# A change to a kernel

A Trainium2 kernel in raw Bass. Each change is traced through the code before it is run; then its result is given, and at the end why.

## The inputs

From the reference program:

~~~python
D_MODEL = 1024
BATCH = 1
SEQ = 512
DEPTH = 1
N_META = 16
HEAD_DIM = 64
SB_HEADS = D_MODEL // (2 * HEAD_DIM)
RW_HEADS = D_MODEL // (2 * HEAD_DIM)
SB_WIDTH = SB_HEADS * HEAD_DIM
RW_WIDTH = RW_HEADS * HEAD_DIM
DECAY_LORA = 64
AAA_LORA = 64
GATE_LORA = 128
RW_SHIFT_WIDTH = 3 * RW_WIDTH + DECAY_LORA + AAA_LORA + GATE_LORA
P_IN = 3 * SB_WIDTH + RW_SHIFT_WIDTH + 2 * D_MODEL
D_FF = -(-8 * D_MODEL // (3 * 256)) * 256
Q_BLOCK = 128
RMS_EPS = 1e-6
GN_EPS = 64e-5
kernel_name = 'hybrid_stickbreak_rwkv7_block'
_drawn_inputs = setup_inputs
def setup_inputs(seed: int = 0) -> dict:
    key = jax.random.key(seed)
    ks = jax.random.split(key, 26)
    nrm = lambda k, shape, s: jax.random.normal(k, shape, jnp.float32) * s
    L = DEPTH
    return {
        'x': nrm(ks[0], (BATCH, SEQ, D_MODEL), 1.0),
        'meta_tokens': nrm(ks[1], (N_META, D_MODEL), 1.0),
        'norm_mix_pre': 1.0 + nrm(ks[2], (L, D_MODEL), 0.05),
        'norm_mix_post': 1.0 + nrm(ks[3], (L, D_MODEL), 0.05),
        'w_in': nrm(ks[4], (L, D_MODEL, P_IN), D_MODEL ** -0.5),
        'rw_shift_mu': jax.random.uniform(ks[5], (L, RW_SHIFT_WIDTH), jnp.float32),
        'rw_decay_up': nrm(ks[6], (L, DECAY_LORA, RW_WIDTH), 0.5 * DECAY_LORA ** -0.5),
        'rw_decay_base': jax.random.uniform(ks[7], (L, RW_WIDTH), jnp.float32, -6.0, -1.0),
        'rw_aaa_up': nrm(ks[8], (L, AAA_LORA, RW_WIDTH), AAA_LORA ** -0.5),
        'rw_aaa_base': nrm(ks[9], (L, RW_WIDTH), 0.1),
        'rw_gate_up': nrm(ks[10], (L, GATE_LORA, RW_WIDTH), GATE_LORA ** -0.5),
        'rw_k_k': 0.85 + nrm(ks[11], (L, RW_WIDTH), 0.1),
        'rw_k_a': 1.0 + nrm(ks[12], (L, RW_WIDTH), 0.1),
        'rw_r_k': nrm(ks[13], (L, RW_HEADS, HEAD_DIM), 0.1),
        'rw_ln_gain': 1.0 + nrm(ks[14], (L, RW_WIDTH), 0.05),
        'rw_ln_bias': nrm(ks[15], (L, RW_WIDTH), 0.02),
        'w_branch_sb': nrm(ks[16], (L, SB_WIDTH, D_MODEL), SB_WIDTH ** -0.5),
        'w_branch_rw': nrm(ks[17], (L, RW_WIDTH, D_MODEL), RW_WIDTH ** -0.5),
        'w_out': nrm(ks[18], (L, D_MODEL, D_MODEL), D_MODEL ** -0.5),
        'norm_ffn_pre': 1.0 + nrm(ks[19], (L, D_MODEL), 0.05),
        'norm_ffn_post': 1.0 + nrm(ks[20], (L, D_MODEL), 0.05),
        'w_ffn_gate': nrm(ks[21], (L, D_MODEL, D_FF), D_MODEL ** -0.5),
        'w_ffn_up': nrm(ks[22], (L, D_MODEL, D_FF), D_MODEL ** -0.5),
        'w_ffn_down': nrm(ks[23], (L, D_FF, D_MODEL), D_FF ** -0.5),
    }
def setup_inputs(seed=0):
    import zlib
    import numpy as np
    out = dict(_drawn_inputs(seed))
    spreads = {}
    factors = {'rw_decay_up': 5.002, 'rw_aaa_base': 2.815, 'rw_ln_bias': 5.548}
    for name, (base, spread) in spreads.items():
        noise = np.random.default_rng([zlib.crc32(name.encode()), seed]).standard_normal(out[name].shape)
        drawn = base * np.exp(spread * noise) if base else spread * noise
        out[name] = __import__('jax').numpy.asarray(drawn.astype(out[name].dtype))
    for name, factor in factors.items():
        out[name] = (out[name] * factor).astype(out[name].dtype)
    return out
~~~

## The kernel

This version passes the check below. Parts that the changes do not touch are left out, as marked.

~~~python
from contextlib import ExitStack
import concourse.bass as bass
from concourse import mybir
F32 = mybir.dt.float32
F32R = mybir.dt.float32r
U8 = mybir.dt.uint8
ALU = mybir.AluOpType
ACT = mybir.ActivationFunctionType
P = 128
D = 1024
SEQ = 512
META = 16
T = META + SEQ
HALF = T // 2
KT = D // P
HD = 64
PAIRS = 4
C = 64
PAD = C - META
NC_ = 1 + SEQ // C
TP = NC_ * C
# ... lines 22 to 32 left out
V_MU, V_DB, V_AB, V_KK, V_KA, V_RK, V_LG, V_LB = 0, 14, 18, 22, 26, 30, 34, 38
NVEC = 42
K_ID, K_TRI, K_CTRI, K_BLK, K_BDS, K_LE, K_RST = 0, 128, 256, 384, 512, 640, 704
# ... lines 36 to 38 left out
SPL = 2
# ... lines 40 to 45 left out
AHEAD = 3
MERGE = []
for _j in range(KT + AHEAD):
    if _j >= AHEAD:
        MERGE += [("branch", _j - AHEAD)]
# ... lines 51 to 53 left out
U_OUT = U_MIX + 3 * KT
U_FFN = U_OUT + KT
U_DOWN = U_FFN + 2 * FT
# ... lines 57 to 66 stand in the diff
             **{f"Y{_j}": ([f"Y{_j}"], [], [f"xt{_j}"], []) for _j in range(1, LEVELS)},
             **{f"R{_j}": ([f"R{_j}"], [f"x{_j}"], [], []) for _j in range(LEVELS - 1)}}
SEQ_ITEMS = {"K": ([], [], [], ["k0", "k1", "a0", "a1", "kh", "bh"]),
# ... lines 70 to 72 left out
             "SA": (["SA"], ["sa"], ["decay"], []),
             "S": (["OUT", "S"], ["out"], ["s"], [])}
ATT_ITEMS = {**{f"Q{_j}": ([f"Q{_j}"], [f"z{_j}"], [], [f"m{_j}"] if _j < 4 else []) for _j in range(5)},
# ... lines 76 to 78 left out
             "H1": ([], [], ["hi1", "lo1"], []), "H0": ([], [], ["hi0", "lo0"], []),
             **{f"C{_j}": ([f"C{_j}"], [], [f"s{_j}"], []) for _j in range(5)},
             "V1": ([], ["w1"], [], []), "V0": ([], ["w0", "wm"], [], []),
             "O": (["O"], ["o"], [], [])}
ITEMS = {"inv": INV_ITEMS, "seq": SEQ_ITEMS, "att": ATT_ITEMS}
# ... lines 84 to 90 stand in the diff
TAIL_FFN = ["silu", "act", "hi", "lo"]
TAIL_2 = [f"{s}{b}" for b in range(QB) for s in ("ms", "rec")] + \
         [f"{s}{b}" for b in range(QB) for s in ("z", "res")]
FFN_AT = len(TAIL_1)
LAST_AT = FFN_AT + FT * len(TAIL_FFN)
def after(steps, n, step):
    return n * len(steps) + steps.index(step) + 1
def mixing_order():
# ... lines 99 to 112 left out
    order = [("inv", 0, "B")]
# ... lines 114 to 135 left out
def build(nc, x, meta, w_in, w_sb, w_rw, w_out, w_g, w_u, w_d, decay_up, aaa_up, gate_up,
          vecs, g_mix_pre, g_mix_post, g_ffn_pre, g_ffn_post, kf, kb, out):
    with ExitStack() as ctx:
        def sem(name):
            return ctx.enter_context(nc.semaphore(name))
# ... lines 141 to 161 left out
        vcol = sb("vec_cols", [P, NVEC + 4])
# ... lines 163 to 167 left out
        blk = consts[:, K_BLK:K_BLK + P]
# ... lines 169 to 174 left out
        qT = sb("qT", [P, PAIRS, SEQ])
# ... lines 176 to 179 left out
        ar = sb("a_r", [P, 2, PAIRS, TP])
# ... lines 181 to 183 left out
        vv = sb("v_t", [P, PAIRS, TP])
        sg = sb("sig_xg", [P, T])
        bonus = sb("bonus", [P, PAIRS, SEQ])
# ... lines 187 to 196 left out
        twx = sb("tanh_xw_xa", [P, T])
        rp = [sb(f"r_pair{i}", [P, T]) for i in range(2)]
        kp = [sb(f"k_pair{i}", [P, T]) for i in range(2)]
        vst = [sb(f"v_stage{i}", [P, T]) for i in range(2)]
        sig_w = sb("sig_w", [P, T])
        csum = sb("csum", [P, T])
        csum_x = sb("csum_x", [P, T])
# ... lines 204 to 206 left out
        a_gate = sb("a_gate", [P, T])
        ksq = sb("k_sq", [P, T])
        rnorm = sb("r_norm", [P, T])
        kkn = sb("kk_n", [P, T])
        bneg = sb("b_neg", [P, T])
        kmod = sb("k_mod", [P, T])
        rkp = sb("rk_prod", [P, T])
        cursor[0] = max(cursor[0], norm_end)
        vrow = sb("vec_rows", [NVEC, P])
        lora = sb("lora", [P, 512])
# ... lines 217 to 244 left out
        sig_t = [sb(f"sig_t{i}", [P, SEQ]) for i in range(2 * AHEAD)]
        mrg_t = [sb(f"merge_t{i}", [P, SEQ]) for i in range(2)]
        mix_end = cursor[0]
        cursor[0] = kv_at
        osb_hi = sb("osb_hi", [P, PAIRS, SEQ], F32R)
        osb_lo = sb("osb_lo", [P, PAIRS, SEQ], F32R)
        cursor[0] = bk_at
        orw_hi = sb("orw_hi", [P, PAIRS, SEQ], F32R)
        orw_lo = sb("orw_lo", [P, PAIRS, SEQ], F32R)
# ... lines 254 to 258 left out
        yo = [sb(f"y_o{i}", [P, SEQ]) for i in range(2)]
# ... lines 260 to 270 left out
        psum = ctx.enter_context(nc.psum_tensor("psum", [P, 8, 512], F32))
        def bank(b, n=512):
            return psum[:, b, 0:n]
        def both(b):
            return psum[:, b:b + 2, 0:HALF]
        def halves(ap):
            return ap.rearrange("p (a b) -> p a b", a=2)
        def quads(b, n):
            return psum[:, b, 0:PAIRS * n].rearrange("p (q n) -> p q n", q=PAIRS)
# ... lines 280 to 289 left out
        w_used = sem("w_used")
# ... lines 291 to 301 left out
        sh_diff = sem("shift_diff")
        shifted = sem("shifted")
        lora_act = sem("lora_act")
# ... lines 305 to 314 stand in the diff
        mrg_dve = sem("merge_dve")
        mrg_hi = sem("merge_hi")
        tail_sq = sem("tail_sq")
# ... lines 318 to 351 left out
        def hi_unit(act, u):
            act.wait_ge(w_in_raw[u % RAW], landed(u))
            if u >= SPL:
                act.wait_ge(w_used, u - SPL + 1)
# ... lines 356 to 360 left out
        def products(u, w0, outs, xh, xl, kts, last=False):
            hi, lo = w_hi[u % SPL], w_lo[u % SPL]
            n = 0
            total = 3 * len(kts)
            for i, k in enumerate(kts):
                for w, xs in ((hi, xh), (hi, xl), (lo, xh)):
                    for o, (c0, c1) in outs:
                        mm = nc.tensor.matmul(o, w[:, (w0 + i) * P:(w0 + i + 1) * P], xs[:, k, c0:c1],
                                              start=(n == 0), stop=(n == total - 1))
                    n += 1
            return mm
        WIDTH = [SEQ - P * j for j in range(QB)] + [SEQ]
        OFF = [sum(WIDTH[:j]) for j in range(QB + 1)]
        KEYS = [(META + P * j, P) for j in range(QB)] + [(0, META)]
        PART = (slice(0, NS // 2), slice(NS // 2, NS))
        I0, I1 = (0, 2), (1, 3)
        S0, S1 = 4, 5
        CBANK, QBANK = 6, 7
        def cols(c):
# ... lines 380 to 385 stand in the diff
            sp.dma_start(xb[0][:], x[0:P, :]).then_inc(x_in[0], 16)
            sp.dma_start(g_row[:], g_mix_pre.to_broadcast([P, D])).then_inc(gain_in, 16)
            sp.dma_start(ident, kf[:, K_ID:K_ID + P]).then_inc(ident_in, 16)
# ... lines 389 to 393 left out
            for dst, src in ((masks_f[:], kb), (consts[:, K_TRI:NK], kf[:, K_TRI:NK]), (lora[0:64, :], decay_up),
                             (lora[64:P, :], aaa_up), (gup[:], gate_up)):
                sp.dma_start(dst, src).then_inc(const_in, 16)
            for u in range(2, U_FFN):
                if u == U_OUT + RAW:
                    sp.wait_ge(w_used, U_OUT)
                    for i, g in enumerate((g_mix_post, g_ffn_pre, g_ffn_post)):
# ... lines 401 to 421 left out
        def _(pool):
# ... lines 423 to 425 left out
            for t in stage:
                pool.wait_ge(n_x, 5)
                g.memset(t[:, 0:1], 0.0).then_inc(edge, 1)
# ... lines 429 to 434 stand in the diff
                pool.wait_ge(prep_dve, after(PREP_DVE, p, "kmod"))
# ... lines 436 to 444 stand in the diff
            g.memset(zs[0][:, OFF[4]:NS], 0.0).then_inc(mix_zero, 1)
            pool.wait_ge(w_used, N_IN)
            g.memset(zs[1][:, OFF[4]:NS], 0.0).then_inc(mix_zero, 1)
            pool.wait_ge(mix_zero, N_ZERO)
            steps = 0
            for kind, n, item in MIXING:
# ... lines 451 to 455 left out
                if (kind, item) == ("inv", "B"):
                    if c:
                        pool.wait_ge(mix_pe, upto(MIX_PE, "inv", c - 1, "A"))
                    for i in range(2):
                        g.tensor_copy(top(b_bd, i), bt[i * C:(i + 1) * C, :, cols(c)]).then_inc(mix_pool, 1)
                if (kind, item) == ("inv", "A"):
# ... lines 462 to 464 left out
                if (kind, item) == ("seq", "K"):
                    pcb = pc[:, :, c:c + 1].to_broadcast([P, PAIRS, C])
                    if c:
                        pool.wait_ge(mix_pe, upto(MIX_PE, "seq", c - 1, "Z"))
                    for src, dst in ((kt, k_bd), (ar[:, 0], a_bd)):
                        for i in range(2):
                            g.tensor_copy(top(dst, i), src[i * C:(i + 1) * C, :, cols(c)]).then_inc(mix_pool, 1)
                    pool.wait_ge(mix_pool, upto(MIX_POOL, "seq", c, "a1"))
                    g.tensor_tensor(kt[:, :, cols(c)], kt[:, :, cols(c)], pcb, ALU.mult).then_inc(mix_pool, 1)
                    g.tensor_tensor(bt[:, :, cols(c)], bt[:, :, cols(c)], pcb, ALU.mult).then_inc(mix_pool, 1)
                if kind == "att" and item[0] == "Q" and item != "Q4":
                    j = int(item[1])
                    pool.wait_ge(mix_act, upto(MIX_ACT, "att", h, f"z{j}"))
# ... lines 478 to 483 stand in the diff
            items = [("osb", 0)]
            for r in range(2):
                items += [("mean", r), ("unit", next(it)), ("var", r), ("unit", next(it)), ("gate", r),
                          ("unit", next(it))]
            return items + [("unit", i) for i in range(2 * AHEAD, len(MERGE))]
        LATE = late_items()
# ... lines 490 to 497 stand in the diff
        def _(act):
            s_ = nc.scalar
            def norm_hi(n, width, c0):
                for h in range(2):
                    act.wait_ge(n_tp, n + h + 1)
                    s_.activation(h_hi[:, 4 * h:4 * h + 4, c0:c0 + width], quads((n + h) % 4, width),
                                  ACT.Copy).then_inc(n_hi, 1)
            def square(i):
                b = BLOCKS[i]
                n = META if b == 4 else P
# ... lines 508 to 529 left out
            for u, (kind, f, p) in enumerate(ORDER):
                act.wait_ge(w_used, u + 1)
                if u == 0:
                    act.wait_ge(edge, 9)
                ps = both(2 * (u % 2))
                if kind in ("xwa", "xg", "r", "k", "v"):
                    if n_shift >= 3:
                        act.wait_ge(shifted, n_shift - 2)
                    s_.activation(halves(stage[n_shift % 3][:, 1:T + 1]), ps, ACT.Copy).then_inc(in_out, 1)
                    n_shift += 1
                elif kind == "sk":
                    s_.activation(halves(kT[:, p, :]), ps, ACT.Copy).then_inc(in_out, 1)
                elif kind == "sv":
                    if p >= 2:
                        act.wait_ge(v_tp, p - 1)
                    s_.activation(halves(vst[p % 2][:]), ps, ACT.Copy).then_inc(in_out, 1)
                else:
                    s_.activation(qT[:, p, :], bank(2 * (u % 2)), ACT.Copy, scale=HD ** -0.5).then_inc(in_out, 1)
                if u + 2 != U_MIX + 1:
                    hi_unit(act, u + 2)
                if u == 1:
                    act.wait_ge(shifted, 1)
                    s_.activation(twx[0:64, :], twx[0:64, :], ACT.Tanh).then_inc(lora_act, 1)
                if u == 2:
                    act.wait_ge(shifted, 2)
                    s_.activation(sg[:], sg[:], ACT.Sigmoid).then_inc(lora_act, 1)
                    act.wait_ge(vec_ok, 2)
                q, step = divmod(u - 5, 4)
# ... lines 558 to 579 stand in the diff
                    s_.activation(rnorm[:], rnorm[:], ACT.Sqrt).then_inc(prep_act, 1)
                if 19 <= u < 23:
                    act.wait_ge(v_tp, u - 18)
                    o = u - 19
                    s_.activation(vtok[:, :, P * o:P * o + P], quads(4, P), ACT.Copy).then_inc(v_out, 1)
                    s_.activation(vmeta[:, P * o:P * o + P], psum[0:META, 5, 0:P], ACT.Copy).then_inc(v_out, 1)
            act.wait_ge(mix_zero, N_ZERO)
            for kind, n, s in MIXING:
                c = h = n
                e = c % 2
                if kind == "inv" and s[0] in "RW":
                    act.wait_ge(mix_pe, upto(MIX_PE, "inv", c, s))
                    dst, bnk = (x_bd[e], I1[e]) if s[0] == "R" else (w_bd[e], I0[e])
                    s_.activation(dst[:], quads(bnk, P), ACT.Copy).then_inc(mix_act, 1)
                if kind == "seq":
                    for name, it, bnk, dst in (("T0", "F", S1, bh_bd), ("T1", "T", S0, kh_bd)):
                        if s == it:
                            act.wait_ge(mix_pe, upto(MIX_PE, "seq", c, name))
                            for i in range(2):
                                s_.activation(top(dst, i), quads(bnk, P)[0:C, :, i * C:(i + 1) * C],
# ... lines 600 to 710 left out
        def _(dve):
# ... lines 712 to 741 left out
            v_.tensor_scalar(vcol[:, NVEC:NVEC + PAIRS], vcol[:, V_KA:V_KA + PAIRS], -1.0, 1.0,
                             ALU.mult, ALU.add).then_inc(vec_ok, 1)
# ... lines 744 to 746 left out
            for u, (kind, f, p) in enumerate(ORDER):
                if kind in ("xwa", "xg", "r", "k", "v"):
                    st = stage[n_shift % 3]
                    dst = {"xwa": twx[:], "xg": sg[:], "r": rp[p % 2][:], "k": kp[p % 2][:],
                           "v": vv[:, p, PAD:TP]}[kind]
                    dve.wait_ge(in_out, u + 1)
                    if n_shift:
                        dve.wait_ge(shifted, n_shift)
                    v_.tensor_sub(diff[:], st[:, 0:T], st[:, 1:T + 1]).then_inc(sh_diff, 1)
                    dve.wait_ge(sh_diff, n_shift + 1)
                    if kind in ("r", "k") and p >= 2:
                        dve.wait_ge(prep_pool, after(PREP_POOL, p - 2, "r"))
                    mu = V_MU + f - RR
                    v_.scalar_tensor_tensor(dst, diff[:], vcol[:, mu:mu + 1], st[:, 1:T + 1],
                                            ALU.mult, ALU.add).then_inc(shifted, 1)
# ... lines 762 to 764 left out
                q, step = divmod(u - 5, 4)
                if q in range(PAIRS) and step == 0:
                    dve.wait_ge(prep_act, after(PREP_ACT, q, "sig"))
# ... lines 768 to 784 stand in the diff
                    v_.tensor_mul(ar[:, 0, q, PAD:TP], kkn[:], p_exc[:]).then_inc(prep_dve, 1)
                    v_.scalar_tensor_tensor(bneg[:], kkn[:], -1.0, a_gate[:], ALU.mult, ALU.mult).then_inc(prep_dve, 1)
                    dve.wait_ge(prep_dve, after(PREP_DVE, q, "bneg"))
# ... lines 788 to 794 stand in the diff
                    v_.tensor_mul(kmod[:], kmod[:], kp[q % 2][:]).then_inc(prep_dve, 1)
# ... lines 796 to 806 stand in the diff
            def pairs_of(ap):
                return ap.unsqueeze(1).to_broadcast([P, PAIRS, ap.shape[1]])
            def twice(ap):
                return ap.unsqueeze(2).to_broadcast([P, PAIRS, 2, C])
            def bd4(ap):
                return ap.rearrange("p q (h n) -> p q h n", h=2)
            def mask4(ap):
                return ap.rearrange("p (h n) -> p h n", h=2).unsqueeze(1).to_broadcast([P, PAIRS, 2, C])
            for kind, n, s in MIXING:
                c = h = n
                e = c % 2
                if kind == "inv" and s == "A":
                    dve.wait_ge(mix_pe, upto(MIX_PE, "inv", c, "A"))
                    ab, rb = quads(I0[e], P)[:, :, 0:C], quads(I0[e], P)[:, :, C:P]
                    v_.tensor_tensor(bd4(aab_bd[e]), twice(ab), mask4(bd_strict), ALU.mult).then_inc(mix_dve, 1)
                    dve.wait_ge(mix_pool, upto(MIX_POOL, "inv", c, "ixt"))
                    v_.copy_predicated(bd4(xt_bd[c % 3]), mask4(bytes_[:, 0:P]), twice(ab)).then_inc(mix_dve, 1)
                    v_.tensor_tensor(arb[c % 3][:], rb, pairs_of(st_le), ALU.mult).then_inc(mix_dve, 1)
                if kind == "inv" and s[0] == "Y":
                    dve.wait_ge(mix_pe, upto(MIX_PE, "inv", c, s))
                    m = int(s[1]) * P
                    v_.copy_predicated(xt_bd[c % 3][:], pairs_of(bytes_[:, m:m + P]), quads(I1[e], P)).then_inc(mix_dve, 1)
                if kind == "seq" and s == "F":
                    dve.wait_ge(mix_pe, upto(MIX_PE, "seq", c, "F"))
                    ak, rk = quads(S0, P)[:, :, 0:C], quads(S0, P)[:, :, C:P]
                    v_.tensor_tensor(bd4(aak_bd), twice(ak), mask4(bd_strict), ALU.mult).then_inc(mix_dve, 1)
                    v_.tensor_tensor(ark[:], rk, pairs_of(st_le), ALU.mult).then_inc(mix_dve, 1)
# ... lines 834 to 857 left out
                if kind == "att" and s[0] == "H":
# ... lines 859 to 861 left out
                    dve.wait_ge(mix_dve, upto(MIX_DVE, "att", h, f"hi{s[1]}"))
                    v_.tensor_sub(sp_lo[:, part], sp_[:, part], sp_hi[:, part].bitcast(F32)).then_inc(mix_dve, 1)
                if kind == "att" and s[0] == "C":
                    j = int(s[1])
                    rows = META if j == 4 else P
                    dve.wait_ge(mix_pe, upto(MIX_PE, "att", h, s))
                    d = zs[h % 2][0:rows, OFF[j]:OFF[j] + WIDTH[j]]
                    v_.tensor_tensor(d, d, psum[0:rows, CBANK, SEQ - WIDTH[j]:SEQ],
                                     ALU.subtract).then_inc(mix_dve, 1)
# ... lines 871 to 878 stand in the diff
                        y = y_of(2 * i + q)
                        v_.scalar_tensor_tensor(y, bank(4 + q), -1.0 / HD, y, ALU.mult, ALU.add).then_inc(post_dve, 1)
                if kind == "var":
                    for q in range(2):
                        dve.wait_ge(post_pe, after(POST_PE, i, f"var{q}"))
                        if i:
                            dve.wait_ge(post_act, after(POST_ACT, i - 1, f"sqrt{q}"))
                        v_.tensor_scalar(yvar[q][:], bank(6 + q), 1.0 / HD, GN_EPS, ALU.mult, ALU.add).then_inc(post_dve, 1)
                        dve.wait_ge(post_dve, after(POST_DVE, i, f"var{q}"))
                        v_.reciprocal(yrec[q][:], yvar[q][:]).then_inc(post_dve, 1)
                if kind == "gate":
                    for q in range(2):
                        p = 2 * i + q
                        y = y_of(p)
                        dve.wait_ge(post_act, after(POST_ACT, i, f"sqrt{q}"))
                        v_.tensor_mul(y, y, yrs[q][:]).then_inc(post_dve, 1)
# ... lines 895 to 907 stand in the diff
                    lo_unit(dve, u + 2)
                    if what == "branch":
                        n = 2 * j
                        dve.wait_ge(w_used, u + 1)
# ... lines 912 to 919 stand in the diff
                        v_.tensor_sub(mg_lo[:, j, :], mrg_t[0][:], mg_hi[:, j, :].bitcast(F32)).then_inc(mrg_dve, 1)
            for k in range(KT):
                lo_unit(dve, U_OUT + k + 2)
            def mean_square(at, steps, b, name, squares):
                dve.wait_ge(tail_sq, squares)
                v_.tensor_scalar(small[:, 8 + b:9 + b], small[:, b:b + 1], 1.0 / D, RMS_EPS,
                                 ALU.mult, ALU.add).then_inc(tail_dve, 1)
                dve.wait_ge(tail_dve, at + steps.index(f"ms{name}{b}") + 1)
                v_.reciprocal(small[:, 16 + b:17 + b], small[:, 8 + b:9 + b]).then_inc(tail_dve, 1)
            def add_normed(at, steps, b, row, roots):
                dve.wait_ge(tail_rs, roots)
                v_.scalar_tensor_tensor(ztok[b][:].rearrange("p (a n) -> p a n", a=2), psum[:, 2 * b:2 * b + 2, :],
                                        small[:, 24 + b:25 + b], grows[:, row, :].rearrange("p (a n) -> p a n", a=2),
                                        ALU.mult, ALU.mult).then_inc(tail_dve, 1)
# ... lines 934 to 978 left out
        def _(pe):
            t_ = nc.tensor
            def norm_transpose(n, src, width):
                for h in range(2):
                    if n + h >= 4:
                        pe.wait_ge(n_lo, n + h - 3)
                    for k in range(4):
                        f = (4 * h + k) * P
                        mm = t_.transpose(quads((n + h) % 4, width)[:, k, :], src[0:width, f:f + P],
                                          ident[0:width, 0:width])
                    mm.then_inc(n_tp, 1)
            pe.wait_ge(ident_in, 16)
            for i, b in enumerate(BLOCKS):
                pe.wait_ge(n_x, i + 1)
                norm_transpose(2 * i, xn[b][:, :], META if b == 4 else P)
            pe.wait_ge(vec_in, 16)
            t_.transpose(psum[:, 7, 0:NVEC], vrow[:], ident[0:NVEC, 0:NVEC]).then_inc(vec_tp, 1)
            pe.wait_ge(n_lo, 10)
            pe.wait_ge(vec_ok, 2)
            for u, (kind, f, p) in enumerate(ORDER):
# ... lines 999 to 1002 left out
                if kind == "sq":
                    outs = [(bank(b), (META, T))]
                else:
                    outs = [(bank(b, HALF), (0, HALF)), (bank(b + 1, HALF), (HALF, T))]
                products(u, 0, outs, h_hi, h_lo, range(KT)).then_inc(w_used, 1)
                q, step = divmod(u - 5, 4)
                hv = ((0, HALF), (HALF, T))
# ... lines 1010 to 1037 stand in the diff
                    pe.wait_ge(in_out, u)
                    if o == 0:
                        pe.wait_ge(prep_dve, after(PREP_DVE, PAIRS - 1, "max"))
                    else:
                        pe.wait_ge(v_out, 2 * o)
                    for b4 in range(QB):
                        t_.transpose(quads(4, P)[:, b4, :], vst[o % 2][:, META + P * b4:META + P * b4 + P], ident)
                    t_.transpose(psum[0:META, 5, 0:P], vst[o % 2][:, 0:META], ident).then_inc(v_tp, 1)
# ... lines 1046 to 1051 stand in the diff
                    for i, (w, m) in enumerate(terms):
                        mm = t_.matmul(outs[:, p, :], w(p), m(p), start=(i == 0), stop=(i == len(terms) - 1))
                return mm
# ... lines 1055 to 1058 left out
            for kind, n, s in MIXING:
# ... lines 1060 to 1062 left out
                a_and_r = lambda p: ar[:, :, p, cols(c)]
                if kind == "inv" and s == "A":
                    pe.wait_ge(mix_pool, upto(MIX_POOL, "inv", c, "b1"))
                    if c >= 2:
                        pe.wait_ge(mix_act, upto(MIX_ACT, "inv", c - 2, f"w{LAST}"))
                    pairs(quads(I0[e], P), [(whole(b_bd), a_and_r)]).then_inc(mix_pe, 1)
                if kind == "inv" and s[0] == "R":
                    pe.wait_ge(mix_dve, upto(MIX_DVE, "inv", c, f"xt{s[1]}"))
                    for p in range(PAIRS):
                        mm = t_.transpose(quads(I1[e], P)[:, p, :], xt_bd[c % 3][:, p, :], ident)
                    mm.then_inc(mix_pe, 1)
                if kind == "inv" and s[0] == "W":
                    j = int(s[1])
                    pe.wait_ge(mix_act, upto(MIX_ACT, "inv", c, f"x{j - 1}"))
# ... lines 1077 to 1082 left out
                if kind == "seq" and s in ("F", "T"):
# ... lines 1084 to 1095 left out
                    for src, bnk in turns:
                        if src is vv:
                            pe.wait_ge(mix_act, upto(MIX_ACT, "seq", c, "bh1"))
                        for p in range(PAIRS):
                            mm = t_.transpose(quads(bnk, P)[0:C, p, :], src[:, p, cols(c)], ident)
# ... lines 1101 to 1115 left out
                if kind == "att":
# ... lines 1117 to 1144 left out
                    if s == "O":
# ... lines 1146 to 1150 left out
                        for j in range(QB):
                            mm = t_.matmul(ps[:, SEQ - WIDTH[j]:SEQ], vtok[:, j, vc], z_h[:, OFF[j]:OFF[j] + WIDTH[j]],
                                           start=False, stop=(j == QB - 1))
                        mm.then_inc(mix_pe, 1)
            for kind, i in LATE:
# ... lines 1156 to 1158 left out
                if kind == "mean":
                    for q in range(2):
                        if i:
                            pe.wait_ge(post_dve, after(POST_DVE, i - 1, f"out{q}"))
                        t_.matmul(bank(4 + q), blk, y_of(2 * i + q), start=True, stop=True).then_inc(post_pe, 1)
                if kind == "var":
                    for q in range(2):
                        pe.wait_ge(post_act, after(POST_ACT, i, f"sq{q}"))
                        t_.matmul(bank(6 + q), blk, ysq[q][:], start=True, stop=True).then_inc(post_pe, 1)
                if kind == "gate":
                    for q in range(2):
                        pe.wait_ge(post_dve, after(POST_DVE, i, f"centre{q}"))
                        f0 = (2 * i + q) * P
                        t_.matmul(bank(4 + q), gup[:, f0:f0 + P], sg[:, META:T], start=True, stop=True).then_inc(post_pe, 1)
                if kind == "unit":
                    u = U_MIX + i
                    what, j = MERGE[i]
                    pe.wait_ge(w_split, u + 1)
                    if what == "branch":
# ... lines 1178 to 1187 stand in the diff
                            pe.wait_ge(gate_out, n - 1)
                        products(u, 0, [(bank(n % 2), (META, T))], h_hi, h_lo, range(KT)).then_inc(w_used, 1)
            def token_major(u0, n, hi, lo):
                for k in range(n):
                    u = u0 + k
                    pe.wait_ge(w_split, u + 1)
                    passes = ((hi, w_hi[u % SPL]), (hi, w_lo[u % SPL]), (lo, w_hi[u % SPL]))
                    for b in range(QB):
                        for i, (xs, w) in enumerate(passes):
                            for h in range(2):
                                mm = t_.matmul(bank(2 * b + h), xs[:, k, P * b:P * b + P], w[:, 512 * h:512 * h + 512],
                                               start=(k == 0 and i == 0), stop=(k == n - 1 and i == 2))
                    mm.then_inc(w_used, 1)
            pe.wait_ge(mrg_dve, 4 * KT)
# ... lines 1202 to 1207 left out
            with pe.Fori(0, N_FFN_LOOP) as i:
                per = 2 * len(TAIL_FFN)
                for s in range(RAW):
# ... lines 1211 to 1213 left out
                    step = 1 + s % 2
# ... lines 1215 to 1261 left out
~~~

## The check

Each version is built for the chip and then run in the instruction-level simulator with its race detector on. The run must end, and the outputs must be finite and agree with the reference within bounds. A version can fail by a data race, a semaphore race, a deadlock, NaN or inf, wrong values, a read of memory that it has not written, or a refusal by the build. The simulator fills memory that was never written with NaN and refuses most reads of bytes that still belong to an earlier tile.

## Change 1, to the kernel above

~~~diff
--- before.py
+++ after.py
@@ -57,10 +57,10 @@
 N_UNITS = U_DOWN + FT
 N_FFN_LOOP = 2 * FT // RAW
 assert U_FFN % SPL == 0 and 2 * FT % RAW == 0 and RAW % SPL == 0
-PREP_PE = ["decay", "aaa", "norm", "bonus"]
-PREP_ACT = ["sig", "aaa", "ksq", "inc", "inv", "exc", "rnorm"]
-PREP_DVE = ["csum", "csum_x", "max", "recip", "kk", "kkn", "a", "bneg", "b", "k_a", "kmod", "rk", "bonus"]
-PREP_POOL = ["chunk", "r", "k"]
+PREP_PE = ["decay", "aaa", "norm"]
+PREP_ACT = ["sig", "ksq", "aaa", "inc", "inv", "exc", "rnorm"]
+PREP_DVE = ["csum", "max", "recip", "kkn", "a", "bneg", "b", "k_a", "kmod", "rk"]
+PREP_POOL = ["csum_x", "kk", "chunk", "r", "k"]
 INV_ITEMS = {"B": ([], [], [], ["b0", "b1"]),
              "A": (["A"], [], ["aab", "xt0", "arb"], ["ixt"]),
              **{f"W{_j}": ([f"W{_j}"], [f"w{_j}"], [], []) for _j in range(1, LEVELS)},
@@ -84,7 +84,8 @@
 POST_PE = ["mean0", "mean1", "var0", "var1", "gate0", "gate1"]
 POST_ACT = ["sq0", "sq1", "sqrt0", "sqrt1", "hi0", "hi1"]
 POST_DVE = ["centre0", "centre1", "var0", "recip0", "var1", "recip1"] + \
-           [f"{s}{i}" for i in range(2) for s in ("norm", "gain", "bonus", "out", "lo")]
+           ["norm0", "gain0", "norm1", "gain1", "out0", "out1"]
+POST_POOL = ["bonus0", "bonus1", "lo0", "lo1"]
 TAIL_1 = [f"{s}{b}" for b in range(QB) for s in ("ms", "rec")] + \
          [f"{s}{b}" for b in range(QB) for s in ("z", "res")] + \
          [f"{s}{b}" for b in range(QB) for s in ("ms_f", "rec_f")] + [f"xn{b}" for b in range(QB)]
@@ -305,10 +306,12 @@
         v_tp = sem("v_tp")
         v_out = sem("v_out")
         prep_pe, prep_act, prep_dve, prep_pool = (sem(f"prep_{e}") for e in ("pe", "act", "dve", "pool"))
+        bonus_pe = sem("bonus_pe")
+        bonus_dve = sem("bonus_dve")
         tri_ok = sem("tri_ok")
         mix_zero = sem("mix_zero")
         mix_pe, mix_act, mix_dve, mix_pool = (sem(f"mix_{e}") for e in ("pe", "act", "dve", "pool"))
-        post_pe, post_act, post_dve = (sem(f"post_{e}") for e in ("pe", "act", "dve"))
+        post_pe, post_act, post_dve, post_pool = (sem(f"post_{e}") for e in ("pe", "act", "dve", "pool"))
         osb_h = sem("osb_h")
         osb_l = sem("osb_l")
         gate_out = sem("gate_out")
@@ -380,6 +383,8 @@
             return slice(c * C, (c + 1) * C)
         def top(ap, h):
             return ap[h * C:(h + 1) * C, :, h * C:(h + 1) * C]
+        def y_of(p):
+            return ar[:, 0, p, C:TP]
         @block.sync
         def _(sp):
             sp.dma_start(xb[4][0:META, :], meta).then_inc(x_in[4], 16)
@@ -429,6 +434,14 @@
             for t in (ar[:, 0], ar[:, 1], bt, kt, vv):
                 g.memset(t[:, :, 0:PAD], 0.0).then_inc(edge, 1)
             for p in range(PAIRS):
+                pool.wait_ge(prep_dve, after(PREP_DVE, p, "csum"))
+                if p:
+                    pool.wait_ge(prep_act, after(PREP_ACT, p - 1, "exc"))
+                    pool.wait_ge(prep_dve, after(PREP_DVE, p - 1, "bneg"))
+                g.tensor_sub(csum_x[:], csum[:], sig_w[:]).then_inc(prep_pool, 1)
+                pool.wait_ge(shifted, 2 + 3 * p + 2)
+                g.tensor_scalar(kkn[:], kp[p % 2][:], vcol[:, V_KK + p:V_KK + p + 1], None,
+                                ALU.mult).then_inc(prep_pool, 1)
                 pool.wait_ge(prep_act, after(PREP_ACT, p, "inc"))
                 g.tensor_copy(pc[:, p, :], p_inc[:, C - 1 - PAD::C]).then_inc(prep_pool, 1)
                 g.tensor_tensor(ar[:, 1, p, PAD:TP], rp[p % 2][:], p_inc[:], ALU.mult).then_inc(prep_pool, 1)
@@ -436,9 +449,8 @@
                 pool.wait_ge(prep_act, after(PREP_ACT, p, "inv"))
                 g.tensor_tensor(kt[:, p, PAD:TP], kmod[:], p_inv[:], ALU.mult).then_inc(prep_pool, 1)
             pool.wait_ge(prep_pool, PAIRS * len(PREP_POOL))
-            pool.wait_ge(prep_dve, after(PREP_DVE, PAIRS - 1, "bonus"))
+            pool.wait_ge(bonus_dve, PAIRS)
             pool.wait_ge(prep_act, after(PREP_ACT, PAIRS - 1, "rnorm"))
-            pool.wait_ge(prep_pe, after(PREP_PE, PAIRS - 1, "bonus"))
             pool.wait_ge(v_tp, PAIRS)
             for t in (b_bd, k_bd, a_bd, bh_bd, kh_bd, v_bd, s_bd):
                 g.memset(t[:], 0.0).then_inc(mix_zero, 1)
@@ -478,6 +490,17 @@
                     d = zs[h % 2][:, OFF[j]:OFF[j] + P]
                     g.affine_select(out=d, in_=d, compare_op=ALU.is_gt, fill=HIDDEN, base=0,
                                     pattern=[[1, P]], channel_multiplier=-1).then_inc(mix_pool, 1)
+            pool.wait_ge(osb_h, 1)
+            g.tensor_sub(osb_lo[:], qT[:], osb_hi[:].bitcast(F32)).then_inc(osb_l, 1)
+            for r in range(PAIRS // 2):
+                for q in range(2):
+                    pool.wait_ge(post_dve, after(POST_DVE, r, f"gain{q}"))
+                    y = y_of(2 * r + q)
+                    g.tensor_add(y, y, bonus[:, 2 * r + q, :]).then_inc(post_pool, 1)
+                for q in range(2):
+                    pool.wait_ge(post_act, after(POST_ACT, r, f"hi{q}"))
+                    p = 2 * r + q
+                    g.tensor_sub(orw_lo[:, p, :], yo[q][:], orw_hi[:, p, :].bitcast(F32)).then_inc(post_pool, 1)
         def late_items():
             gates = [m for m in MERGE if m[0] != "branch"][:2 * AHEAD]
             it = iter(range(2 * AHEAD))
@@ -490,8 +513,6 @@
         def gate_no(i):
             kind, j = MERGE[i]
             return 2 * j + (kind == "gate_rw")
-        def y_of(p):
-            return ar[:, 0, p, C:TP]
         def norm_cols(b):
             return (0, META) if b == 4 else (META + P * b, P)
         @block.scalar
@@ -558,22 +579,22 @@
                 if q in range(PAIRS) and step == 0:
                     act.wait_ge(prep_pe, after(PREP_PE, q, "decay"))
                     if q:
-                        act.wait_ge(prep_dve, after(PREP_DVE, q - 1, "kmod"))
+                        act.wait_ge(prep_dve, after(PREP_DVE, q - 1, "k_a"))
                     s_.activation(halves(sig_w[:]), both(4), ACT.Sigmoid,
                                   bias=vcol[:, V_DB + q:V_DB + q + 1]).then_inc(prep_act, 1)
-                    act.wait_ge(prep_pe, after(PREP_PE, q, "aaa"))
-                    s_.activation(halves(a_gate[:]), both(6), ACT.Sigmoid,
-                                  bias=vcol[:, V_AB + q:V_AB + q + 1]).then_inc(prep_act, 1)
                     act.wait_ge(shifted, 2 + 3 * q + 2)
                     s_.activation(ksq[:], kp[q % 2][:], ACT.Square,
                                   scale=vcol[:, V_KK + q:V_KK + q + 1]).then_inc(prep_act, 1)
                 if q in range(PAIRS) and step == 1:
+                    act.wait_ge(prep_pe, after(PREP_PE, q, "aaa"))
+                    s_.activation(halves(a_gate[:]), both(6), ACT.Sigmoid,
+                                  bias=vcol[:, V_AB + q:V_AB + q + 1]).then_inc(prep_act, 1)
                     if q:
                         act.wait_ge(prep_pool, after(PREP_POOL, q - 1, "k"))
                     act.wait_ge(prep_dve, after(PREP_DVE, q, "csum"))
                     s_.activation(p_inc[:], csum[:], ACT.Exp, scale=-DEC).then_inc(prep_act, 1)
                     s_.activation(p_inv[:], csum[:], ACT.Exp, scale=DEC).then_inc(prep_act, 1)
-                    act.wait_ge(prep_dve, after(PREP_DVE, q, "csum_x"))
+                    act.wait_ge(prep_pool, after(PREP_POOL, q, "csum_x"))
                     s_.activation(p_exc[:], csum_x[:], ACT.Exp, scale=-DEC).then_inc(prep_act, 1)
                 if q in range(PAIRS) and step == 2:
                     act.wait_ge(prep_dve, after(PREP_DVE, q, "recip"))
@@ -768,17 +789,18 @@
                     if q:
                         dve.wait_ge(prep_act, after(PREP_ACT, q - 1, "exc"))
                     v_.tensor_tensor_scan(csum[:], reset, sig_w[:], 0.0, ALU.mult, ALU.add).then_inc(prep_dve, 1)
-                    dve.wait_ge(prep_dve, after(PREP_DVE, q, "csum"))
-                    v_.tensor_sub(csum_x[:], csum[:], sig_w[:]).then_inc(prep_dve, 1)
+                if q - 1 in range(PAIRS) and step == 0:
+                    dve.wait_ge(bonus_pe, q)
+                    m = HALF - META
+                    v_.tensor_mul(bonus[:, q - 1, 0:m], psum[:, 6, META:HALF], vv[:, q - 1, C:C + m])
+                    v_.tensor_mul(bonus[:, q - 1, m:SEQ], psum[:, 7, 0:HALF], vv[:, q - 1, C + m:TP]).then_inc(bonus_dve, 1)
                 if q in range(PAIRS) and step == 1:
                     dve.wait_ge(prep_pe, after(PREP_PE, q, "norm"))
                     v_.tensor_scalar(halves(ksq[:]), both(4), 1e-24, None, ALU.max).then_inc(prep_dve, 1)
                     dve.wait_ge(prep_dve, after(PREP_DVE, q, "max"))
                     v_.reciprocal(rnorm[:], ksq[:]).then_inc(prep_dve, 1)
-                    v_.tensor_scalar(kkn[:], kp[q % 2][:], vcol[:, V_KK + q:V_KK + q + 1], None,
-                                     ALU.mult).then_inc(prep_dve, 1)
                 if q in range(PAIRS) and step == 2:
-                    dve.wait_ge(prep_dve, after(PREP_DVE, q, "kk"))
+                    dve.wait_ge(prep_pool, after(PREP_POOL, q, "kk"))
                     dve.wait_ge(prep_act, after(PREP_ACT, q, "rnorm"))
                     v_.tensor_mul(kkn[:], kkn[:], rnorm[:]).then_inc(prep_dve, 1)
                     dve.wait_ge(prep_dve, after(PREP_DVE, q, "kkn"))
@@ -788,7 +810,7 @@
                     v_.tensor_mul(bt[:, q, PAD:TP], bneg[:], p_inv[:]).then_inc(prep_dve, 1)
                     if q:
                         dve.wait_ge(prep_pool, after(PREP_POOL, q - 1, "k"))
-                        dve.wait_ge(prep_pe, after(PREP_PE, q - 1, "bonus"))
+                        dve.wait_ge(bonus_pe, q)
                     v_.tensor_scalar(kmod[:], a_gate[:], vcol[:, V_KA + q:V_KA + q + 1],
                                      vcol[:, NVEC + q:NVEC + q + 1], ALU.mult, ALU.add).then_inc(prep_dve, 1)
                     dve.wait_ge(prep_dve, after(PREP_DVE, q, "k_a"))
@@ -796,11 +818,6 @@
                     dve.wait_ge(prep_dve, after(PREP_DVE, q, "kmod"))
                     v_.scalar_tensor_tensor(rkp[:], rp[q % 2][:], vcol[:, V_RK + q:V_RK + q + 1], kmod[:],
                                             ALU.mult, ALU.mult).then_inc(prep_dve, 1)
-                if q in range(PAIRS) and step == 3:
-                    dve.wait_ge(prep_pe, after(PREP_PE, q, "bonus"))
-                    m = HALF - META
-                    v_.tensor_mul(bonus[:, q, 0:m], psum[:, 6, META:HALF], vv[:, q, C:C + m])
-                    v_.tensor_mul(bonus[:, q, m:SEQ], psum[:, 7, 0:HALF], vv[:, q, C + m:TP]).then_inc(prep_dve, 1)
             dve.wait_ge(mix_zero, N_ZERO)
             dve.wait_ge(w_split, U_MIX + 1)
             v_.tensor_copy(tri_r[:], consts[:, K_TRI:K_TRI + 2 * P]).then_inc(tri_ok, 1)
@@ -871,8 +888,6 @@
             for kind, i in LATE:
                 if kind == "osb":
                     lo_unit(dve, U_MIX + 1)
-                    dve.wait_ge(osb_h, 1)
-                    v_.tensor_sub(osb_lo[:], qT[:], osb_hi[:].bitcast(F32)).then_inc(osb_l, 1)
                 if kind == "mean":
                     for q in range(2):
                         dve.wait_ge(post_pe, after(POST_PE, i, f"mean{q}"))
@@ -895,13 +910,11 @@
                         dve.wait_ge(post_dve, after(POST_DVE, i, f"norm{q}"))
                         v_.tensor_scalar(y, y, vcol[:, V_LG + p:V_LG + p + 1], vcol[:, V_LB + p:V_LB + p + 1],
                                          ALU.mult, ALU.add).then_inc(post_dve, 1)
-                        dve.wait_ge(post_dve, after(POST_DVE, i, f"gain{q}"))
-                        v_.tensor_add(y, y, bonus[:, p, :]).then_inc(post_dve, 1)
-                        dve.wait_ge(post_dve, after(POST_DVE, i, f"bonus{q}"))
+                    for q in range(2):
+                        p = 2 * i + q
+                        dve.wait_ge(post_pool, after(POST_POOL, i, f"bonus{q}"))
                         dve.wait_ge(post_pe, after(POST_PE, i, f"gate{q}"))
-                        v_.tensor_mul(yo[q][:], bank(4 + q), y).then_inc(post_dve, 1)
-                        dve.wait_ge(post_act, after(POST_ACT, i, f"hi{q}"))
-                        v_.tensor_sub(orw_lo[:, p, :], yo[q][:], orw_hi[:, p, :].bitcast(F32)).then_inc(post_dve, 1)
+                        v_.tensor_mul(yo[q][:], bank(4 + q), y_of(p)).then_inc(post_dve, 1)
                 if kind == "unit":
                     u = U_MIX + i
                     what, j = MERGE[i]
@@ -912,8 +925,9 @@
                         dve.wait_ge(gate_out, n + 2)
                         if j:
                             dve.wait_ge(mrg_dve, 4 * j)
-                        v_.tensor_mul(mrg_t[0][:], bank(2), sig_t[n % (2 * AHEAD)][:]).then_inc(mrg_dve, 1)
-                        v_.tensor_mul(mrg_t[1][:], bank(3), sig_t[(n + 1) % (2 * AHEAD)][:]).then_inc(mrg_dve, 1)
+                        b = 2 + 2 * (j % 2)
+                        v_.tensor_mul(mrg_t[0][:], bank(b), sig_t[n % (2 * AHEAD)][:]).then_inc(mrg_dve, 1)
+                        v_.tensor_mul(mrg_t[1][:], bank(b + 1), sig_t[(n + 1) % (2 * AHEAD)][:]).then_inc(mrg_dve, 1)
                         dve.wait_ge(mrg_dve, 4 * j + 2)
                         v_.tensor_add(mrg_t[0][:], mrg_t[0][:], mrg_t[1][:]).then_inc(mrg_dve, 1)
                         dve.wait_ge(mrg_hi, j + 1)
@@ -1010,28 +1024,27 @@
                 if u == 2:
                     pe.wait_ge(const_in, 16 * 5)
                 if q in range(PAIRS) and step == 0:
-                    f0 = q * P
                     pe.wait_ge(lora_act, 1)
                     if q:
                         pe.wait_ge(prep_dve, after(PREP_DVE, q - 1, "max"))
                     for i, (c0, c1) in enumerate(hv):
-                        mm = t_.matmul(bank(4 + i, HALF), lora[0:64, f0:f0 + P], twx[0:64, c0:c1], start=True, stop=True)
+                        mm = t_.matmul(bank(4 + i, HALF), lora[0:64, q * P:q * P + P], twx[0:64, c0:c1], start=True, stop=True)
                     mm.then_inc(prep_pe, 1)
+                if q - 1 in range(PAIRS) and step == 0:
+                    pe.wait_ge(prep_dve, after(PREP_DVE, q - 1, "rk"))
+                    for i, (c0, c1) in enumerate(hv):
+                        mm = t_.matmul(bank(6 + i, HALF), blk, rkp[:, c0:c1], start=True, stop=True)
+                    mm.then_inc(bonus_pe, 1)
+                if q in range(PAIRS) and step == 1:
                     if q:
-                        pe.wait_ge(prep_dve, after(PREP_DVE, q - 1, "bonus"))
+                        pe.wait_ge(bonus_dve, q)
                     pe.wait_ge(shifted, 1)
                     for i, (c0, c1) in enumerate(hv):
-                        mm = t_.matmul(bank(6 + i, HALF), lora[64:P, f0:f0 + P], twx[64:P, c0:c1], start=True, stop=True)
+                        mm = t_.matmul(bank(6 + i, HALF), lora[64:P, q * P:q * P + P], twx[64:P, c0:c1], start=True, stop=True)
                     mm.then_inc(prep_pe, 1)
-                if q in range(PAIRS) and step == 1:
                     pe.wait_ge(prep_act, after(PREP_ACT, q, "ksq"))
                     for i, (c0, c1) in enumerate(hv):
                         mm = t_.matmul(bank(4 + i, HALF), blk, ksq[:, c0:c1], start=True, stop=True)
-                    mm.then_inc(prep_pe, 1)
-                if q in range(PAIRS) and step == 3:
-                    pe.wait_ge(prep_dve, after(PREP_DVE, q, "rk"))
-                    for i, (c0, c1) in enumerate(hv):
-                        mm = t_.matmul(bank(6 + i, HALF), blk, rkp[:, c0:c1], start=True, stop=True)
                     mm.then_inc(prep_pe, 1)
                 if 19 <= u < 23:
                     o = u - 19
@@ -1046,6 +1059,7 @@
             pe.wait_ge(in_out, N_IN)
             pe.wait_ge(v_out, 2 * PAIRS)
             pe.wait_ge(prep_dve, PAIRS * len(PREP_DVE))
+            pe.wait_ge(bonus_dve, PAIRS)
             pe.wait_ge(mix_zero, N_ZERO)
             def pairs(outs, terms):
                 for p in range(PAIRS):
@@ -1178,10 +1192,12 @@
                         if j == 0:
                             pe.wait_ge(osb_l, 1)
                             pe.wait_ge(post_dve, 2 * len(POST_DVE))
-                        else:
-                            pe.wait_ge(mrg_dve, 4 * j - 2)
-                        products(u, 0, [(bank(2), (0, SEQ))], osb_hi, osb_lo, range(PAIRS))
-                        products(u, PAIRS, [(bank(3), (0, SEQ))], orw_hi, orw_lo, range(PAIRS)).then_inc(w_used, 1)
+                            pe.wait_ge(post_pool, 2 * len(POST_POOL))
+                        if j >= 2:
+                            pe.wait_ge(mrg_dve, 4 * (j - 2) + 2)
+                        b = 2 + 2 * (j % 2)
+                        products(u, 0, [(bank(b), (0, SEQ))], osb_hi, osb_lo, range(PAIRS))
+                        products(u, PAIRS, [(bank(b + 1), (0, SEQ))], orw_hi, orw_lo, range(PAIRS)).then_inc(w_used, 1)
                     else:
                         n = gate_no(i)
                         if n >= 2:
~~~

### Trace

1. Hunks in order.
- Name lists: PREP_PE, PREP_ACT, PREP_DVE and PREP_POOL become 3, 7, 10 and 5 names. POST_DVE becomes 12, and POST_POOL has 4.
- Semaphores: `bonus_pe`, `bonus_dve` and `post_pool` are added. `y_of` moves up.
- Pool prep: it writes `csum_x` and `kkn`. The wait before the memsets is now `bonus_dve`.
- Pool late: it writes `osb_lo`, adds the bonus to y, and writes `orw_lo`.
- ACT prep: `ksq` moves before `aaa`, `aaa` moves to step 1, the `sig` wait becomes `k_a`, and `exc` waits on Pool.
- DVE prep: csum_x and kk leave, and the bonus moves to step 0 of the next pair.
- DVE late: the osb_lo, bonus and lo operations leave.
- DVE and PE merge: banks are 2,3 for even j and 4,5 for odd j.
- PE prep: the bonus goes to the next step 0 and aaa to step 1. A wait is added before mixing.

2. Do the lists match issue order? DVE does csum (step 0), max and recip (step 1), then kkn, a, bneg, b, k_a, kmod, rk (step 2), which is 10. ACT does sig, ksq, then aaa, inc, inv, exc, then rnorm, which is 7. Pool does csum_x, kk, chunk, r, k, which is 5. PE does decay, then aaa, norm, which is 3. POST_DVE issues centre×2, (var, recip)×2, (norm, gain)×2, out×2, which is 12. All agree, so each `after` names the intended increment.

3. Pool's `csum_x`, p=0: it waits `prep_dve` ≥ 1. The scan had waited for sig, so csum and sig_w are both ready. At p=1 it waits prep_dve ≥ 11, prep_act ≥ 6 (the old reader of csum_x) and prep_dve ≥ 6 (bneg, after a: the old readers of kkn). Can sig_w be overwritten under Pool? ACT's sig q is issued after ACT's own `act.wait_ge(prep_pool, after(PREP_POOL, q - 1, "csum_x"))` one pair earlier. Can csum? DVE waits for exc q-1, and exc waited for csum_x. Both are held.

4. Pool's `kk` reads `kp[p % 2]` after shifted ≥ 4+3p, the value ACT uses for the same k. The next writer of that buffer waits prep_pool ≥ after(p-2,"r"), and r comes after kk. DVE's kkn multiply waits for kk. `vcol` was completed by DVE before csum. All operands are in SBUF, so the Pool engine may touch them, and the [P,1] scalar is fp32. The eight cores each keep their own partitions, so the Trainium skill's GPSIMD page gives no cross-core hazard here.

5. ACT's buffers with the weaker `k_a` wait. a_gate for q is written at step 1; its last readers are bneg and k_a of q-1, both covered at step 0. ksq was last read by recip q-1, which precedes k_a. p_exc and p_inv: ACT waits csum q (count 10q+1), after a and b of q-1. p_inc, and Pool's read of p_inv in k: the wait on Pool's k stays. The kmod and rk reads that the old wait also covered touch neither sig_w, a_gate nor ksq.

6. PSUM banks 4 to 7 over a pair. Decay q writes 4,5 after max q-1. Norm q writes them after ksq q, whose count includes sig's read. Bonus q-1 writes 6,7 after rk q-1; rk came after bneg's use of a_gate, so ACT's read of 6,7 is complete. Aaa q writes 6,7 after bonus_dve ≥ q. Rkp is rewritten only after `dve.wait_ge(bonus_pe, q)`. The last bonus falls at u=21 (q=4, step 0) on banks 6,7, while v transposes at u=19..22 use 4,5. For u=1, divmod gives q=-1, so no stray block fires.

7. Is there a circular wait at q=1? PE u=9: decay 1 after max 0 (u=6), then bonus 0 after rk 0 (DVE u=7). ACT u=9: sig 1. DVE u=9: csum 1, then bonus 0 with bonus_pe ≥ 1. PE u=10: aaa needs bonus_dve ≥ 1, already reached. ACT u=10: aaa, inc, and exc after Pool's csum_x 1, which follows Pool k 0 (kmod 0 at u=7, inv 0 at u=6). DVE u=11: kkn needs kk 1 and rnorm 1. Pool reaches kk before the wait for inc. Every dependency points backwards. At the last pair DVE u=21 needs only rk of u=19. ORDER is left out, but the old inc 1 already depended on csum 1 at DVE u=9, so a shift needing Pool's r1 could not stand at or before that place in a passing kernel.

8. The bonus's first multiply has no increment. Does bonus_dve cover it? It counts the second multiply on a strict FIFO DVE queue. The DVE page warns that DRAIN is not a data fence, so this rests on in-order completion; the second multiply's reads and writes are disjoint from the first's, and both have moderate length (248 then 264 columns). The former prep_dve increment guarded the same pair of writes for PE, so the new semaphore covers no smaller set.

9. Entry to mixing: the Pool memsets reuse prep scratch. The removed wait is prep_pe bonus. bonus_dve ≥ 4 needs bonus_pe 4, hence PE's rkp reads, and follows all of DVE's prep. rnorm, Pool completion and v_tp stay. PE also waits for bonus_dve ≥ 4 before using 6,7 again.

10. Late Pool. osb_lo waits `osb_h` as DVE did, and its ACT producer lies in left-out lines. Does osb_h cover the PE reads of the memory under osb_lo? osb_hi is allocated in the same region and is written by ACT before that increment; the exact wait is unseen. Pool adds the bonus after gain q, and DVE's out waits `post_pool` for it. Out at r=1 rewrites yo[q], which Pool's lo of r=0 reads: out0 waits post_pool ≥ 5, and both lo increments are numbers 3 and 4. Closed for q=0 and q=1. ACT's hi readers are covered, since lo waited for them.

11. Gate matmuls still wait centre; mean at r=1 waits out, the last read of bank 4+q. Norm1 and gain1 are issued before out0, so Pool's bonus1 cannot be held by hi0. No cycle.

12. Merge: j=0 uses 2,3, j=1 uses 4,5 and j=2 uses 2,3 after mrg_dve ≥ 2. For j=7, banks 4,5 wait for 22, the two multiplies of j=5. Banks 4,5 at j=1: out was their last reader, and j=0 waited post_dve ≥ 24. Gates use `bank(n % 2)`, so 0,1 only. post_pool ≥ 8 covers orw_lo and, through hi, orw_hi. DVE guards mrg_t by 4j, mrg_hi is kept, and the output transition waits mrg_dve ≥ 32.

13. `y_of` is defined before the blocks and captures `ar`; POST_POOL is at module level. Three more semaphores and no new buffer raise no space question.

14. No fault is found. The riskiest new access is DVE's rewrite of yo while Pool may still read it, closed by `dve.wait_ge(post_pool, after(POST_POOL, i, f"bonus{q}"))`. The remaining doubt lies in left-out ACT lines and in overlaid memory. The forecast is a pass.

Verdict before the run: it passes the check (chance of passing: 88 in 100).

### Result

The version passed the check.

## Why change 1 passed

A near version read memory that it had not written, or went out of bounds:

~~~text
RuntimeError: Attempt to read data for sbuf tensor y_o0_164 (id: 121) accessed memory that's potentially conflicting with
  - w_bd0_122 (line 150, 
~~~

From that version to this one:

~~~diff
--- before.py
+++ after.py
@@ -85,5 +85,5 @@
 POST_ACT = ["sq0", "sq1", "sqrt0", "sqrt1", "hi0", "hi1"]
 POST_DVE = ["centre0", "centre1", "var0", "recip0", "var1", "recip1"] + \
-           [f"{s}{i}" for i in range(2) for s in ("norm", "gain", "out")]
+           ["norm0", "gain0", "norm1", "gain1", "out0", "out1"]
 POST_POOL = ["bonus0", "bonus1", "lo0", "lo1"]
 TAIL_1 = [f"{s}{b}" for b in range(QB) for s in ("ms", "rec")] + \
~~~

A semaphore count names an operation only if the name list follows the issue order; this rule comes from the code, through `after`. DVE now issues norm0, gain0, norm1, gain1 and then, in a second `for q in range(2)` loop, the two multiplies into `yo[q]`. The list `["norm0", "gain0", "norm1", "gain1", "out0", "out1"]` matches, so in round 0 out0 is count 11 and out1 is count 12.

The near version's list ran norm, gain, out per q, and it differs only there. Its out0 is count 9, which the real norm1 meets two increments before `yo[0]` is written. Its gain1 is count 11, which is really out0. A reader waiting for out0 could then start early. The message reports a read of `y_o0` while its bytes potentially conflict with `w_bd0`, which fits. The reader is likely ACT's hi copy; its wait is left out, and the message does not name the instruction.

Other places hold by printed lines. Out waits for Pool's `bonus{q}`, which in round 1 also implies that round 0's `lo0` and `lo1` have read `yo`. In prep, aaa waits `pe.wait_ge(bonus_dve, q)` before it rewrites banks 6 and 7.

The trace in hindsight. The forecast was right. Step 2 decided it: it counted POST_DVE against the issue order, 12 names in the same sequence, which is exactly what the near version got wrong. It did not say what a wrong order would expose; step 14 called the rewrite of `yo` the riskiest access, while the near run failed on a read of `y_o0`, likely too early. One clause of step 5 is false: the old `sig` wait on `kmod` did not cover the rk read, because `rk` comes after `kmod` in PREP_DVE; its conclusion holds, since rk reads none of sig_w, a_gate or ksq. Step 10 rested on left-out ACT lines for `osb_h`, and step 7 partly on the left-out ORDER. The pass supports both for this schedule in the simulator. Step 8's reliance on in-order DVE completion for the first bonus multiply is accepted by the simulator; its behaviour on a chip is not run.

To carry over. When a change splits or reorders a loop whose increments are counted through a name list, write the issue order beside the list and compare every position; an equal total does not show that each wait names the right operation.
